# A change to a kernel

A Trainium2 kernel in Tile. Each change is traced through the code before it is run; then its result is given, and at the end why.

## The inputs

From the reference program:

~~~python
D_MODEL = 1024
BATCH = 1
SEQ = 1024
DEPTH = 1
DEC_BATCH = 8
DEC_SEQ = 16
PAST_LEN = 1024
CHUNK = 64
Q_BLOCK = 128
M_EXPAND = 2
D_INNER = M_EXPAND * D_MODEL
M_HEADDIM = 64
M_HEADS = D_INNER // M_HEADDIM
M_GROUPS = 8
M_HPG = M_HEADS // M_GROUPS
D_STATE = 128
CONV_K = 4
CONV_DIM = D_INNER + 2 * M_GROUPS * D_STATE
SSD_CHUNK = CHUNK
A_HEADS = 16
A_HEADDIM = 64
D_ATTN = A_HEADS * A_HEADDIM
IN_SIZES = (D_INNER, CONV_DIM, M_HEADS, D_ATTN, D_ATTN, D_ATTN, A_HEADS, D_ATTN, D_MODEL, D_MODEL)
D_IN = D_INNER + CONV_DIM + M_HEADS + 4 * D_ATTN + A_HEADS + 2 * D_MODEL
DN_ALPHA = (2 * DEPTH) ** 0.25
DN_BETA = (8 * DEPTH) ** -0.25
LN_EPS = 1e-5
RMS_EPS = 1e-5
kernel_name = 'hybrid_ssd_fox_stream_step'
~~~

The reference program's inputs, by name, type and shape:

~~~text
x_prompt: float32 [1, 1024, 1024]
x_sample: float32 [8, 16, 1024]
cache_k: float32 [1, 8, 1024, 16, 64]
cache_v: float32 [1, 8, 1024, 16, 64]
cache_logf: float32 [1, 8, 1024, 16]
state_ssm: float32 [1, 8, 32, 64, 128]
state_conv: float32 [1, 8, 3, 4096]
w_in: float32 [1, 1024, 12336]
conv_w: float32 [1, 4, 4096]
conv_b: float32 [1, 4096]
dt_bias: float32 [1, 32]
a_log: float32 [1, 32]
d_skip: float32 [1, 32]
mnorm_w: float32 [1, 2048]
b_f: float32 [1, 16]
b_merge: float32 [1, 2048]
w_br_m: float32 [1, 2048, 1024]
w_br_a: float32 [1, 1024, 1024]
w_out: float32 [1, 1024, 1024]
ln_g: float32 [1, 1024]
ln_b: float32 [1, 1024]
~~~

## The kernel

This version passes the check below. Parts that the changes do not touch are left out, as marked.

~~~python
from contextlib import ExitStack
import numpy as np
import concourse.bacc as bacc
import concourse.bass as bass
import concourse.tile as tile
from concourse import mybir
from concourse._compat import with_exitstack
from concourse.bass_utils import run_bass_kernel_spmd
F32 = mybir.dt.float32
F32R = mybir.dt.float32r
BF16 = mybir.dt.bfloat16
AF = mybir.ActivationFunctionType
ALU = mybir.AluOpType
PSUM = bass.MemoryType.PSUM
DRAM = bass.MemoryType.DRAM
P = 128
D = 1024
KT = 8
SEQ = 1024
NB = 8
NS = 8
T = SEQ + P
CW = 384
NCH = 3
PAD = 3
SW = 19
EPS = 1e-5
DN_ALPHA = 2.0 ** 0.25
BIG = 1.0e30
QSCALE = -0.125
GATES_SSD = 4
GATES_FOX = 4
Z0, XS0, B0, C0, DT0 = 0, 2048, 4096, 5120, 6144
Q0, K0, V0, F0, G0, MM0, MA0 = 6176, 7200, 8224, 9248, 9264, 10288, 11312
GROUP_ORDER = ("z0", "x0", "x1", "z1", "b", "c")
def in_tiles():
    order = []
    for g in range(8):
        at = {"z0": Z0 + 256 * g, "z1": Z0 + 256 * g + 128, "x0": XS0 + 256 * g, "x1": XS0 + 256 * g + 128,
              "b": B0 + 128 * g, "c": C0 + 128 * g}
        order += [(at[n], 0.5 if n[0] == "z" else None) for n in GROUP_ORDER]
    gates = [(MM0 + 128 * j, 0.5) for j in range(8)] + [(MA0 + 128 * j, 0.5) for j in range(8)]
    order += gates[:GATES_SSD]
    for hp in range(8):
        if hp:
            order.append(gates[GATES_SSD + hp - 1])
        order += [(G0 + 128 * hp, 0.5), (Q0 + 128 * hp, QSCALE), (K0 + 128 * hp, None)]
    return order + gates[GATES_SSD + 7:]
def conv_order():
    return [ct for g in range(8) for ct in (2 * g, 2 * g + 1, 16 + g, 24 + g)]
CONST_COLS = {}
# ... lines 52 to 73 left out
def masks():
    i = np.arange(P)
    st, t = i // 16, i % 16
    b4, q = i // 32, i % 16
    out = []
    for half in range(2):
        out.append(~((st[None, :] == (4 * half + b4)[:, None]) & (t[None, :] <= q[:, None])))
    out.append(i[:, None] > i[None, :])
    return np.ascontiguousarray(np.stack([np.where(m, BIG, 0.0) for m in out], 1).astype(np.float32))
class Flow:
    def __init__(self):
        self.gen, self.wait, self.later = None, 0.0, []
    def spend(self, ticks):
        self.wait -= ticks
    def start(self, gen):
        self.drain()
        self.gen, self.wait = gen, 1.0
    def step(self):
        try:
            ticks = next(self.gen)
            self.wait += ticks
        except StopIteration:
            self.gen = None
    def tick(self):
        for item in self.later[:]:
            item[0] -= 1
            if item[0] <= 0:
                self.later.remove(item)
                item[1]()
        self.wait -= 1.0
        while self.gen is not None and self.wait <= 0:
            self.step()
    def after(self, ticks, fn):
        self.later.append([ticks, fn])
    def drain(self):
        while self.gen is not None:
            self.step()
        while self.later:
            self.later.pop(0)[1]()
@with_exitstack
def trunk_step(ctx: ExitStack, tc: tile.TileContext, I, O):
    nc = tc.nc
    ve, ac, po, te, sy = nc.vector, nc.scalar, nc.gpsimd, nc.tensor, nc.sync
    dr = ctx.enter_context(tc.tile_pool(name="dr", bufs=1, space=DRAM))
    ps = ctx.enter_context(tc.tile_pool(name="ps", bufs=1, space=PSUM))
    tp_stack = ExitStack()
    pt_pool = dict.fromkeys("tyu", tp_stack.enter_context(tc.tile_pool(name="pst", bufs=1, space=PSUM)))
    cp = ctx.enter_context(tc.tile_pool(name="cp", bufs=1))
    wp = ctx.enter_context(tc.tile_pool(name="wp", bufs=2))
    flow = Flow()
    lazy = {}
    def pt(tag, name):
        return pt_pool.get(tag, ps).tile([P, 512], F32, tag=tag, name=name, bufs=lazy.get("bufs", {}).get(tag, 2))
    banks = ["d"]
    def bank(name):
        banks.append(banks.pop(0))
        return pt(banks[-1], name)
    def ch(c):
        return slice(c * CW, (c + 1) * CW)
    ym_d = dr.tile([16, P, T], F32, name="ym_d")
    ya_d = dr.tile([8, P, T], F32, name="ya_d")
    ss_d = dr.tile([8, T], F32, name="ss_d")
    rs_d = dr.tile([8, T], F32, name="rs_d")
    mn_d = dr.tile([8, 4, 2, 256], F32, name="mn_d")
    cs_d = dr.tile([P, SEQ + P], F32, name="cs_d")
    up_d = dr.tile([8, P, 768], F32, name="up_d")
    ac_d = dr.tile([32, T], F32, name="ac_d")
    rc_d = dr.tile([8, 4, 2, 256], F32, name="rc_d")
    gate_d = dr.tile([16, P, T], F32, name="gate_d")
    v_d = dr.tile([9, P, D], F32, name="v_d")
    ident = cp.tile([P, P], F32, name="ident")
    ident_bf = cp.tile([P, P], BF16, name="ident_bf")
    ckt = cp.tile([P, 8, 16], F32, name="ckt")
    dcol = cp.tile([P, 16], F32, name="dcol")
    mcol = cp.tile([P, 16], F32, name="mcol")
    bcol = cp.tile([P, 16], F32, name="bcol")
    epst = cp.tile([P, 1], F32, name="epst")
# ... lines 151 to 154 left out
    def fetch():
        if todo:
            src, scale, cols = todo.pop(0)
            i = count[0]
            count[0] += 1
            raw = wp.tile([P, 1024], F32, tag="wr", name=f"wr{i}", bufs=1)
            sy.dma_start(raw[:, :cols], src)
            raws.append((i, raw, scale, cols))
    def split(more=True):
# ... lines 164 to 166 left out
        hi = wp.tile([P, 1024], F32R, tag="wh", name=f"wh{i}")
        lo = wp.tile([P, 1024], F32R, tag="wl", name=f"wl{i}")
        with tc.high_priority(6000):
            if scale is None:
                ac.copy(hi[:, :cols], raw[:, :cols])
                lazy.get("sub", po).tensor_tensor(lo[:, :cols], raw[:, :cols], hi[:, :cols].bitcast(F32), ALU.subtract)
            else:
                ac.mul(hi[:, :cols], raw[:, :cols], scale)
# ... lines 175 to 179 left out
    def next_w():
        w = ready.pop(0)
        split()
        return w
    def passes(out, n, wcol, rhs, evac):
        for k in range(n):
            wh, wl = wcol(k)
            xh, xl = rhs(k)
            te.matmul(out, wh, xh, start=(k == 0), stop=False)
            te.matmul(out, wh, xl, start=False, stop=False)
            te.matmul(out, wl, xh, start=False, stop=(k == n - 1))
            if k == n - 1:
                evac()
            if k % 2:
                flow.tick()
    xp = ctx.enter_context(tc.tile_pool(name="xp", bufs=1))
    def x_slots(name):
        return [(xp.tile([P, KT, CW], F32R, tag=f"xhi{c}", name=f"{name}h{c}"),
                 xp.tile([P, KT, CW], F32R, tag=f"xlo{c}", name=f"{name}l{c}")) for c in range(NCH)]
    def dense(rhs, evac):
        hi, lo = next_w()
        for c in range(NCH):
            d = bank(f"d{count[0]}_{c}")[:, :CW]
            passes(d, KT, lambda k: (hi[:, k * P:(k + 1) * P], lo[:, k * P:(k + 1) * P]),
                   lambda k: (rhs[c][0][:, k, :], rhs[c][1][:, k, :]), lambda: evac(c, d))
    X = x_slots("x")
    ssd_stack = ExitStack()
    s1 = ssd_stack.enter_context(tc.tile_pool(name="s1", bufs=1))
    nacum = s1.tile([P, 9, 32], F32, name="nacum")
    wdt = s1.tile([P, 9, 32], F32, name="wdt")
    dtm = s1.tile([P, 9, 32], F32, name="dtm")
    ea = s1.tile([P, 8, 32], F32, name="ea")
    eas = s1.tile([P, 8, 32], F32, name="eas")
    xac = s1.tile([P, 32], F32, name="xac")
    ones = s1.tile([P, 32], F32, name="ones")
    cw = s1.tile([P, 32, 4], F32, name="cw")
    cb = s1.tile([P, 32], F32, name="cb")
    ncol = I["const"].shape[1]
    cst = s1.tile([P, ncol], F32, name="cst")
    ceo = s1.tile([P, 2, 4, 2, 16], F32, name="ceo")
    def C(n):
        at, w = CONST_COLS[n]
        return cst[:, at:at + w]
    pro_stack = ExitStack()
    pp = pro_stack.enter_context(tc.tile_pool(name="pp", bufs=1, side="right"))
    dbf = pp.tile([P, 48], F32, name="dbf")
    alog = pp.tile([P, 32], F32, name="alog")
    dsk = pp.tile([P, 32], F32, name="dsk")
    clf = pp.tile([P, 8, P], F32, name="clf")
    sfx = pp.tile([P, SEQ + 1], F32, name="sfx")
    nsf = pp.tile([P, SEQ], F32, name="nsf")
    catm = pp.tile([P, 9, 48], F32, name="catm")
    ff = pp.tile([16, P], F32, name="ff")
    pre = pp.tile([P, 8, 16], F32, name="pre")
    acf = pp.tile([32, T], F32, name="acf")
    cpro = pp.tile([P, I["const2"].shape[1]], F32, name="cpro")
    fones = pp.tile([P, P], F32, name="fones")
    v_stack = ExitStack()
    vp = v_stack.enter_context(tc.tile_pool(name="vp", bufs=1))
    wv = [(vp.tile([P, D], F32R, name=f"vh{k}"), vp.tile([P, D], F32R, name=f"vl{k}")) for k in range(KT)]
    def CP(n):
        at, w = CONST_COLS[n]
        return cpro[:, at:at + w]
    def load_x(c, k, n):
        ks = slice(k, k + n)
        xr = vp.tile([P, 2, CW], F32, tag="xr", name=f"xr{c}_{k}", bufs=3)
        sy.dma_start(xr[:, 0:n], I["xT"][c][:, ks, :])
        ac.copy(X[c][0][:, ks, :], xr[:, 0:n])
        ve.tensor_tensor(X[c][1][:, ks, :], xr[:, 0:n], X[c][0][:, ks, :].bitcast(F32), ALU.subtract)
    def load_wv(k, n):
        ns = slice(512 * n, 512 * n + 512)
        raw = vp.tile([P, 512], F32, tag="wvr", name=f"wvr{k}_{n}", bufs=4)
        sy.dma_start(raw[:], I["wv"][k][:, ns])
        ac.copy(wv[k][0][:, ns], raw[:])
        ve.tensor_tensor(wv[k][1][:, ns], raw[:], wv[k][0][:, ns].bitcast(F32), ALU.subtract)
    def by_tokens(d, b, k, wh, wl):
        c, js = b // 3, slice(b % 3 * P, b % 3 * P + P)
        xh, xl = X[c][0][:, k, js], X[c][1][:, k, js]
        te.matmul(d, xh, wh, start=(k == 0), stop=False)
        te.matmul(d, xh, wl, start=False, stop=False)
        te.matmul(d, xl, wh, start=False, stop=(k == KT - 1))
    def value_product(d, b, n, k):
        ns = slice(512 * n, 512 * n + 512)
        by_tokens(d[:], b, k, wv[k][0][:, ns], wv[k][1][:, ns])
    def value_out(d, b, n):
        ns = slice(512 * n, 512 * n + 512)
        vf = vp.tile([P, 512], F32, tag="vf", name=f"vf{b}_{n}", bufs=3)
        ac.copy(vf[:], d[:])
        sy.dma_start(O["v"][b][:, ns], vf[:])
        sy.dma_start(v_d[b][:, ns], vf[:])
    with tc.manual_schedule():
# ... lines 271 to 283 left out
        wd = vp.tile([P, KT, 2, 48], F32R, name="wd")
        raw = vp.tile([P, 512], F32, tag="wvr", name="wdr", bufs=4)[:, :KT * 48]
# ... lines 286 to 302 left out
        def narrow():
            for c in range(NCH):
                d = pt("d", f"dtf{c}")
                for k in range(KT):
                    xh, xl = X[c][0][:, k, :], X[c][1][:, k, :]
                    te.matmul(d[:96, :CW], wd[:, k].rearrange("p i m -> p (i m)"), xh, start=(k == 0), stop=False)
                    te.matmul(d[:96, :CW], wd[:, k].rearrange("p i m -> p (i m)"), xl, start=False, stop=(k == KT - 1))
                t = vp.tile([P, 2, CW], F32, tag="xr", name=f"dt{c}", bufs=3)[:96, 0, :]
                ac.copy(t, d[:96, :CW])
                dts.append(t)
        def narrow_out():
            for b0, n in ((0, 5), (5, 4)):
                tp = pt("t", f"dtft{b0}")[:, :96 * n]
                for b in range(b0, b0 + n):
                    te.transpose(tp[:, 96 * (b - b0):96 * (b - b0) + 96], dts[b // 3][:, b % 3 * P:b % 3 * P + P],
                                 ident[0:96, 0:96])
                tv = tp.rearrange("p (b i c) -> p b i c", i=2, c=48)
                ub = u[:, b0:b0 + n, :]
                ve.tensor_tensor(ub, tv[:, :, 0, :], dbf[:, None, :].to_broadcast([P, n, 48]), ALU.add)
                ve.tensor_tensor(ub, ub, tv[:, :, 1, :], ALU.add)
        u = pp.tile([P, 9, 48], F32, name="u")
# ... lines 324 to 337 left out
    spa = ssd_stack.enter_context(tc.tile_pool(name="spa", bufs=1, reuse_waits="tile"))
    def tables():
# ... lines 340 to 352 left out
        e, s, s2, pl = (pp.tile([P, W9], F32, name=n) for n in ("e", "s", "s2", "pl"))
# ... lines 354 to 401 left out
        ma = pp.tile([P, 8, 32], F32, name="ma")
# ... lines 403 to 432 left out
    def conv_dense(ct, name, sconv, nconv):
        out, raws_ = [], []
        def evac(c, d):
            raw = spa.tile([P, PAD + 256 + 8 * SW], F32, tag="raw", name=f"raw{name}_{c}", bufs=5)
            acc = spa.tile([P, CW], F32, tag="acc", name=f"acc{name}_{c}", bufs=16)
# ... lines 438 to 462 left out
    def silu_dense(pool, tag, name, bufs, whole=None):
        out = []
        def evac(c, d):
            if whole is None:
                z = pool.tile([P, CW], F32, tag=tag, name=f"{name}_{c}", bufs=bufs)[:]
            else:
                z = whole[:, ch(c)]
            ac.activation(z, d, AF.Tanh)
            ve.scalar_tensor_tensor(z, z, 1.0, d, ALU.add, ALU.mult)
            out.append(z)
        dense(X, evac)
        return out
    def group_dense(g):
        sconv = spa.tile([P, 4, 24], F32, tag="sconv", name=f"sconv{g}", bufs=2)
        nconv = spa.tile([P, 4, 27], F32, tag="nconv", name=f"nconv{g}", bufs=2)
# ... lines 478 to 488 left out
    def group(g, r):
        sp = lazy["spb"]
        xs, z, Bf, Cf = [r["x0"], r["x1"]], [r["z0"], r["z1"]], r["b"], r["c"]
        s0 = sp.tile([P, 8, 256], F32, tag="s0", name=f"s0_{g}", bufs=1)
        sy.dma_start(s0[:], I["state_ssm"][g])
        hs = slice(4 * g, 4 * g + 4)
        Y = 2.25
        st = {"S": None}
        xdt, wx, bt, Sb, mm, ces, yps, cbms = {}, {}, {}, {}, {}, {}, {}, {}
        sqs = sp.tile([P, 3, CW], F32, tag="sqs", name=f"sqs{g}", bufs=1)
        def transp(b):
# ... lines 500 to 504 left out
            xdt[b] = sp.tile([P, 4, 64], F32, tag="xdt", name=f"xdt{g}_{b}", bufs=4)
            wx[b] = sp.tile([P, 4, 64], F32, tag="wx", name=f"wx{g}_{b}", bufs=4)
            bt[b] = sp.tile([P, P], F32, tag="bt", name=f"bt{g}_{b}", bufs=3)
# ... lines 508 to 513 left out
            parts = sp.tile([P, 768], F32R, tag="parts", name=f"parts{g}", bufs=1)
# ... lines 515 to 521 left out
        def stack():
            stk = sp.tile([112, 4, 384], F32R, tag="stk", name=f"stk{g}", bufs=1)
            src = up_d[g].rearrange("(q i t) c -> i t q c", q=4, i=2)
            for i in range(2):
                for r, (b0, w0) in enumerate(((0, 256), (0, 512), (128, 256))):
                    rows_ = slice(64 * i + 16 * r, 64 * i + 16 * r + 16)
                    sy.dma_start(stk[rows_, :, 0:128].bitcast(F32), src[i][:, :, b0:b0 + 128])
                    sy.dma_start(stk[rows_, :, 128:384].bitcast(F32), src[i][:, :, w0:w0 + 256])
            return stk
        def cbt(c):
            cbp = pt("t" if c else "y", f"cb{g}_{c}")
            for j in range(3):
                js = slice(j * P, (j + 1) * P)
                te.matmul(cbp[:, js], Bf[c][:, js], Cf[c][:, js], start=True, stop=True)
            cbm = sp.tile([P, 3, P], F32, tag="cbm", name=f"cbm{g}_{c}", bufs=2)
            n = 3 if c < 2 else 2
            ve.tensor_tensor(cbm[:, :n, :], cbp[:, :n * P].rearrange("p (j l) -> p j l", j=n),
                             C("tri")[:, None, :].to_broadcast([P, n, P]), ALU.mult)
            if c == 2:
                ve.tensor_tensor(cbm[:, 2, :], cbp[:, 256:CW], C("bd"), ALU.mult)
            cbms[c] = cbm
        def states(c):
# ... lines 544 to 551 left out
            for b, dv in zip(blks, dS):
                Sb[b] = S = st["S"]
                Sn = sp.tile([P, 4, 64], F32, tag="S", name=f"S{g}_{b}", bufs=4)
# ... lines 555 to 560 left out
        def rows(c, i):
            for e in range(2):
                h = 4 * g + 2 * i + e
                ce = sp.tile([P, CW], F32, tag="ce", name=f"ce{c}_{h}", bufs=4)
                sy.dma_start(ce[:], ac_d[h:h + 1, ch(c)].to_broadcast([P, CW]))
                ces[c, 2 * i + e] = ce
        def decay(c, i):
            w = CW if c < 2 else 256
            for e in range(2):
                h = 4 * g + 2 * i + e
                m = sp.tile([P, 3, P], F32, tag="m", name=f"m{c}_{h}", bufs=4)
# ... lines 572 to 578 left out
                ve.tensor_tensor(m[:], m[:], cbms[c][:], ALU.mult)
                po.tensor_tensor(ce[:, :w], ce[:, :w], Cf[c][:, :w], ALU.mult)
                mm[c, 2 * i + e] = m
        def readout(c, i):
# ... lines 583 to 596 left out
            yt = sp.tile([P, CW], F32, tag="yt", name=f"yt{g}_{c}_{i}", bufs=2)
            ve.scalar_tensor_tensor(yt[:], xs[i][c][:], dcol[:, 2 * g + i:2 * g + i + 1], yp[:, :CW],
                                    ALU.mult, ALU.add)
            zc = z[i][c]
            po.tensor_tensor(zc, zc, yt[:], ALU.mult)
            sy.dma_start(ym_d[2 * g + i][:, ch(c)], zc)
            if i == 0:
                ac.activation(sqs[:, c, :], zc, AF.Square)
            else:
                ac.activation(yt[:], zc, AF.Square)
                po.tensor_tensor(sqs[:, c, :], sqs[:, c, :], yt[:], ALU.add)
        def sample_out():
            cv = Cf[2][:, 256:].rearrange("p (j i w) -> p j i w", j=4, i=2)
            for i in range(2):
                po.tensor_copy(ceo[:, i, :, i, :], cv[:, :, i, :])
            yo = pt("u", f"yo{g}")
            for i in range(2):
# ... lines 614 to 617 left out
            yos = sp.tile([P, 4, 64], F32, tag="yos", name=f"yos{g}", bufs=1)
# ... lines 619 to 621 left out
        def sample_decay(q):
            sv = s0[:].rearrange("p b (h d) -> p b h d", h=4)
            for bb in range(2 * q, 2 * q + 2):
                po.tensor_tensor(sv[:, bb], sv[:, bb],
                                 eas[:, bb, hs][:, :, None].to_broadcast([P, 4, 64]), ALU.mult)
        def sample_state(h, i, stk):
            sv = s0[:].rearrange("p (h q i) c -> p h i q c", h=2, i=2)
            up = pt("ut"[i], f"up{g}_{h}_{i}")
            rows_ = slice(64 * i, 64 * i + 48)
            for q in range(2):
                te.matmul(up[:, 256 * q:256 * q + 256], stk[rows_, 2 * h + q, 0:128],
                          stk[rows_, 2 * h + q, 128:384], start=True, stop=True)
            part = sv[:, h, i]
            ve.tensor_tensor(part, part, up[:].rearrange("p (q c) -> p q c", q=2), ALU.add)
# ... lines 636 to 670 left out
        sy.dma_start(O["ssm_p"][g], st["S"][:])
        pss = pt("y" if g < 7 else "t", f"ss{g}")
        for c in range(NCH):
            te.matmul(pss[32 * c:32 * c + 32, :CW], ones[:], sqs[:, c, :], start=True, stop=True)
        srow = sp.tile([P, CW], F32, tag="yt", name=f"srow{g}", bufs=2)
# ... lines 676 to 678 left out
    def gate_dense(j, pool, tag, bufs):
        def evac(c, d):
            t = pool.tile([P, CW], F32, tag=tag, name=f"gate{j}_{c}", bufs=bufs)
            ac.activation(t[:], d, AF.Tanh, bias=bcol[:, j:j + 1])
            sy.dma_start(gate_d[j][:, ch(c)], t[:])
        dense(X, evac)
    def halves(c):
        n = CW if c < 2 else 256
        return slice(0, n), slice(c * CW, c * CW + n)
    def gate_and_q(hp):
        fp = lazy["f0"] if hp % 2 == 0 else lazy["fp"]
        r = {}
        gs = r["gs"] = (fp if hp % 2 == 0 else lazy["fq"]).tile([P, T], F32, tag="gs", name=f"gs{hp}", bufs=1)
        silu_dense(fp, None, None, None, whole=gs)
        qh = r["qh"] = fp.tile([P, SEQ], F32R, tag="qh", name=f"qh{hp}", bufs=1)
        ql = r["ql"] = fp.tile([P, SEQ], F32R, tag="ql", name=f"ql{hp}", bufs=1)
        qbd = r["qbd"] = fp.tile([P, 8, 2, 16], F32, tag="qbd", name=f"qbd{hp}", bufs=1)
        po.memset(qbd[:], 0.0)
        def evac_q(c, d):
            a, b = halves(c)
            ac.copy(qh[:, b], d[:, a])
            ve.tensor_tensor(ql[:, b], d[:, a], qh[:, b].bitcast(F32), ALU.subtract)
            if c == 2:
                for e in range(2):
                    hr = slice(64 * e, 64 * e + 64)
                    ac.copy(qbd[hr, :, e, :], d[hr, 256:].rearrange("p (b w) -> p b w", w=16))
        dense(X, evac_q)
        return r
    def keys(hp, r):
        fp = lazy["fp"]
        kh = r["kh"] = fp.tile([P, SEQ], F32R, tag="kh", name=f"kh{hp}", bufs=1)
        kl = r["kl"] = fp.tile([P, SEQ], F32R, tag="kl", name=f"kl{hp}", bufs=1)
        knew = r["knew"] = fp.tile([P, P], F32, tag="knew", name=f"knew{hp}", bufs=2)
        def evac_k(c, d):
            a, b = halves(c)
            kf = fp.tile([P, CW], F32, tag="kv1", name=f"kf{hp}_{c}", bufs=3)
            ac.copy(kf[:], d)
            sy.dma_start(O["k"][hp][:, ch(c)], kf[:])
            if c == 2:
                po.tensor_copy(knew[:], kf[:, 256:])
            ac.copy(kh[:, b], d[:, a])
            ve.tensor_tensor(kl[:, b], d[:, a], kh[:, b].bitcast(F32), ALU.subtract)
        dense(X, evac_k)
        return r
    kvs = []
    EXT = {"b": 64, "a": 64, "c": 96}
    def load(what, hp, half, i):
        if hp < 8:
            t = lazy["fp"].tile([P, 4, 512], F32, tag="kv", name=f"{what}c{hp}_{half}_{i}", bufs=3)
            ac.dma_start(t[:], I["cache_" + what][hp, half, i])
            kvs.append(t)
    def pair(hp, r):
        fp, fq = lazy["fp"], lazy["fq"]
        X_ = mybir.AxisListType.X
        gs, qh, ql, qbd, kh, kl, knew = (r[n] for n in ("gs", "qh", "ql", "qbd", "kh", "kl", "knew"))
        vt = fp.tile([P, 9, P], F32, tag="vt", name=f"vt{hp}", bufs=1)
        S, mb, ext = {}, {}, lazy["ext"]
        diag = mask_bf[:, 2:3, :].to_broadcast([P, 2, P])
        def load_vt():
            sy.dma_start(vt[:], v_d[:, :, P * hp:P * hp + P].rearrange("b p d -> p b d"))
        def rows_of(j):
            if j == 0:
                S[0] = S[1, "t"][:, :, 4:6, :]
                return
            tag, n = ("st6", 6) if j == 2 else ("st8", 8)
            t = S[j, "t"] = fp.tile([P, 2, n, 256], F32, tag=tag, name=f"st{hp}_{j}", bufs=1)
            S[j] = t[:, :, 0:2 * j + 2, :]
        def scores(j, i):
            if i == 0:
                rows_of(j)
            last = i == j
            if last:
                po.memset(S[j][:, :, 2 * i + 1, 0:P], BIG)
            ps2 = lazy["sp2"].tile([P, 2, 512], F32, tag="s2", name=f"s{hp}_{j}_{i}", bufs=2)
            for x in range(2):
                ks = slice((2 * i + x) * P, (2 * i + x + 1) * P)
                q0 = P if last and x else 0
                qs = slice(256 * j + q0, 256 * j + 256)
                for at, (kk, qq) in enumerate(((kh, qh), (kh, ql), (kl, qh))):
# ... lines 758 to 761 left out
            for x in range(2):
                kb, q0 = 2 * i + x, P if last and x else 0
                for e in range(2):
                    ac.activation(S[j][:, e, kb, q0:], ps2[:, e, 256 * x + q0:256 * x + 256], AF.Identity,
                                  bias=ckt[:, kb, 2 * hp + e:2 * hp + e + 1])
                if last:
                    w = S[j][:, :, kb, q0:q0 + P]
                    po.tensor_tensor(w, w, diag, ALU.add)
        def least(j, i):
            if i == 0:
                S[j, "f"] = fp.tile([P, 2, 2, 256], F32, tag="fold", name=f"fm{hp}_{j}", bufs=1)
                if j:
                    return
            f = S[j, "f"][:]
            if i:
                f = f.rearrange("p k e q -> p e k q")
                ve.tensor_tensor(f, S[j][:, :, 0:2, :] if i == 1 else f, S[j][:, :, 2 * i:2 * i + 2, :], ALU.min)
            if i == j:
                a, b = (S[0][:, :, 0, :], S[0][:, :, 1, :]) if j == 0 else (S[j, "f"][:, 0], S[j, "f"][:, 1])
                ve.tensor_tensor(S[j, "f"][:, 0], a, b, ALU.min)
        def turn(f, out, op, name):
            t = fp.tile([P, 512], F32, tag="turn", name=f"t{name}", bufs=1)
            ve.transpose(t[:], f)
            ve.tensor_reduce(out, t[:].rearrange("p (b k) -> p b k", k=32), X_, op)
        def across(at, m, op, name):
            tp = pt("u" if name == "ma_" else "y", f"ac{name}{hp}")
            te.transpose(tp[:, :P], ext[:], ident[:])
            row = fq.tile([P, 32], F32, tag="row", name=f"row{name}{hp}", bufs=2)
            rs = slice(at, at + m)
            ve.tensor_reduce(row[rs, :], tp[rs, :P].rearrange("p (g q) -> p q g", g=4), X_, op)
            return row[rs, :]
        def mins(j, at, unit):
            c0 = EXT[unit] + 16 * at
            turn(S[j, "f"][:, 0].rearrange("p e q -> p (e q)"), ext[:, c0:c0 + 16], ALU.min, f"m{hp}_{j}")
        def share(unit, js):
            n, j0 = len(js), js[0]
            row = across(EXT[unit], 16 * n, ALU.min, f"m{unit}_")
            sy.dma_start(mn_d[hp, j0:j0 + n].rearrange("j e (b q) -> (j e b) q", q=32), row)
            t = fp.tile([P, 2 if unit == "a" else 1, 2, 256], F32, tag="mb" if unit == "b" else "mb2",
                        name=f"mb{hp}_{unit}", bufs=1)
            sy.dma_start(t[:, 0:n], mn_d[hp, j0:j0 + n].rearrange("j e q -> (j e q)")[None].to_broadcast([P, 512 * n]))
            for i, j in enumerate(js):
                mb[j] = t[:, i]
        def less(j, part, parts):
            n = 2 * j + 2
            k0, k1 = n * part // parts, n * (part + 1) // parts
            w = S[j][:, :, k0:k1, :]
            ve.tensor_tensor(w, w, mb[j][:, :, None, :].to_broadcast([P, 2, k1 - k0, 256]), ALU.subtract)
        def weights(j, part, parts):
            n = 2 * j + 2
            w = S[j][:, :, n * part // parts:n * (part + 1) // parts, :]
            ac.activation(w, w, AF.Exp, scale=-1.0)
        def values(*js):
            o = pt("u", f"o{hp}_{js[0]}")
            for at, j in reversed(list(enumerate(js))):
                n = 2 * j + 2
                for kb in range(n):
                    q0 = P if kb == n - 1 else 0
                    for e in range(2):
                        te.matmul(o[64 * e:64 * e + 64, 256 * at + q0:256 * at + 256],
                                  vt[:, kb, 64 * e:64 * e + 64], S[j][:, e, kb, q0:256],
                                  start=(kb == 0), stop=(kb == n - 1))
            qs = slice(256 * js[0], 256 * js[0] + 256 * len(js))
            ve.tensor_tensor(gs[:, qs], gs[:, qs], o[:, :256 * len(js)], ALU.mult)
        def fold(j):
            s, n = S[j], j + 1
            while n > 1:
                h = 2 * (n // 2)
                ve.tensor_tensor(s[:, :, 0:h, :], s[:, :, 0:h, :], s[:, :, 2 * n - h:2 * n, :], ALU.add)
                n -= h // 2
            f = S[j, "f"] = fp.tile([P, 2, 2, 256], F32, tag="fold", name=f"fs{hp}_{j}", bufs=1)
            ve.tensor_tensor(f[:, 0], s[:, :, 0, :], s[:, :, 1, :], ALU.add)
        def sums(j):
            fold(j)
            turn(S[j, "f"][:, 0].rearrange("p e q -> p (e q)"), ext[:, 16 * j:16 * j + 16], ALU.add, f"s{hp}_{j}")
        def turned(prob, name):
            PT = fp.tile([P, 9, P], F32, tag="PT", name=f"PT{name}", bufs=1)
            tp = lazy["sp2"].tile([P, 8, P], F32, tag="s2", name=f"tp{name}", bufs=2)
            tn = pt("y", f"tn{name}")
            for b in range(9):
                te.transpose(tp[:, b, :] if b < 8 else tn[:, :P], prob[:, b * P:(b + 1) * P], ident[:])
            ac.copy(PT[:, 0:8, :], tp[:])
            ac.copy(PT[:, 8, :], tn[:, :P])
            return PT
        st = {}
        biases = {}
        def s_bias(half):
            r0 = hp * 16 + half * 8
            t = biases[half] = fq.tile([P, T], F32, tag="sbias", name=f"sb{hp}_{half}", bufs=1)
            ac.dma_start(t[:], cs_d[r0:r0 + 8, None, :].to_broadcast([8, 16, T]))
        def s_scores(half):
            prob = fp.tile([P, T], F32, tag="prob", name=f"ps{hp}_{half}", bufs=1)
            mn = fp.tile([P, 4], F32, tag="mn", name=f"mns{hp}_{half}", bufs=2)
            sums = fp.tile([P, 1], F32, tag="ssum", name=f"ssum{hp}_{half}", bufs=2)
            old = lazy["sp2"].tile([P, 2, 512], F32, tag="s2", name=f"ss{hp}_{half}", bufs=2)
# ... lines 857 to 865 left out
            for j in range(4):
                te.matmul(new[32 * j:32 * j + 32, :P], qls[j], knew[:], start=False, stop=True)
            for at, (ks, src) in enumerate(((slice(0, SEQ), old[:].rearrange("p i k -> p (i k)")),
                                            (slice(SEQ, T), new[:, :P]))):
                ve.tensor_tensor_reduce(prob[:, ks], src, biases[half][:, ks], scale=1.0, scalar=3.0e38,
                                        op0=ALU.add, op1=ALU.min, accum_out=mn[:, at:at + 1])
            ve.tensor_tensor(mn[:, 3:4], mn[:, 0:1], mn[:, 1:2], ALU.min)
            st[half] = dict(prob=prob, sums=sums, mn=mn)
        def s_weights(half):
            s = st[half]
            ac.activation(s["prob"][:], s["prob"][:], AF.Exp, bias=s["mn"][:, 3:4], scale=-1.0, accum_out=s["sums"][:])
        def s_values(half, part):
            s = st[half]
            if part == 0:
                s["o"] = pt("y", f"so{hp}_{half}")
            vc = kvs.pop(0)
            for kb in range(4 * part, (4, 9)[part]):
                for j in range(4):
                    rhs = vc[:, j, (kb % 4) * P:(kb % 4) * P + P] if kb < 8 else vt[:, 8, :]
                    te.matmul(s["o"][32 * j:32 * j + 32, :P], s["PT"][:, kb, 32 * j:32 * j + 32], rhs,
                              start=(kb == 0), stop=(kb == 8))
        def s_norm(half):
            s = st[half]
            ve.reciprocal(s["sums"][:], s["sums"][:])
            s["os"] = fq.tile([P, P], F32, tag="os", name=f"os{hp}_{half}", bufs=1)
            ve.tensor_scalar(s["os"][:], s["o"][:, :P], s["sums"][:, 0:1], None, ALU.mult)
        def s_out(half):
            tp = pt("u", f"sot{hp}_{half}")
            te.transpose(tp[:, :P], st[half]["os"][:], ident[:])
            tv = tp[:, :P].rearrange("p (b e q) -> p b e q", b=4, e=2)
            gv = gs[:, SEQ + 64 * half:SEQ + 64 * half + 64].rearrange("p (b q) -> p b q", b=4)
            for e in range(2):
                hr = slice(64 * e, 64 * e + 64)
                ve.tensor_tensor(gv[hr], gv[hr], tv[hr, :, e, :], ALU.mult)
        def turn_s(half):
            st[half]["PT"] = turned(st[half]["prob"], f"s{hp}_{half}")
        def norms():
            row = across(0, 64, ALU.add, "s")
            ve.reciprocal(row, row)
            sy.dma_start(rc_d[hp].rearrange("j e (b q) -> (j e b) q", q=32), row)
        def norm_rows():
            rb = S["rb"] = fq.tile([P, 4, 256], F32, tag="rb", name=f"rb{hp}", bufs=1)
            for e in range(2):
                sy.dma_start(rb[64 * e:64 * e + 64], rc_d[hp][:, e, :][None].to_broadcast([64, 4, 256]))
        def normed():
            po.tensor_tensor(gs[:, :SEQ], gs[:, :SEQ], S["rb"][:].rearrange("p j q -> p (j q)"), ALU.mult)
        def store():
            ac.dma_start(ya_d[hp], gs[:])
        before = lazy.pop("after", None)
        lazy["after"] = (lambda: s_out(1), norms, norm_rows, normed, store)
        def last(i):
            if before:
                before[i]()
        plan = [
            (0.0, 2.6, (scores, 3, 0), (scores, 3, 1), (least, 3, 0), (s_bias, 0)),
            (2.0, 0.0, (load_vt,)),
            (3.2, 0.2, (last, 0)),
            (5.0, 0.2, (last, 1)),
            (5.4, 0.0, (least, 3, 1)),
            (6.0, 2.4, (scores, 3, 2), (scores, 3, 3)),
            (8.0, 0.0, (last, 2)),
            (9.4, 0.0, (least, 3, 2)),
            (11.0, 0.0, (least, 3, 3), (mins, 3, 0, "b")),
            (12.0, 2.6, (scores, 2, 0), (scores, 2, 1), (last, 3)),
            (15.4, 0.0, (least, 2, 0), (least, 2, 1)),
            (18.6, 0.2, (share, "b", (3,)), (last, 4)),
            (20.0, 3.4, (scores, 2, 2), (s_scores, 0)),
            (23.0, 0.0, (least, 2, 2), (mins, 2, 0, "c")),
            (25.5, 0.0, (load, "v", hp, 0, 1)),
            (27.1, 0.0, (s_weights, 0)),
            (30.3, 0.2, (share, "c", (2,)), (less, 3, 0, 4), (less, 3, 1, 4)),
            (31.1, 0.0, (weights, 3, 0, 4), (less, 3, 2, 4), (less, 3, 3, 4)),
            (31.9, 0.0, (weights, 3, 1, 4)),
            (32.7, 1.2, (turn_s, 0)),
            (33.3, 0.0, (weights, 3, 2, 4)),
            (34.7, 0.0, (weights, 3, 3, 4)),
            (35.4, 0.0, (less, 2, 0, 3), (less, 2, 1, 3), (less, 2, 2, 3)),
            (35.8, 8.0, (values, 3), (sums, 3), (s_values, 0, 0), (s_values, 0, 1), (s_norm, 0)),
            (37.2, 0.0, (weights, 2, 0, 3), (load, "k", hp, 1, 0)),
            (38.4, 0.0, (weights, 2, 1, 3)),
            (39.8, 0.0, (weights, 2, 2, 3), (load, "k", hp, 1, 1), (s_bias, 1)),
            (45.7, 4.4, (values, 2), (scores, 1, 0), (scores, 1, 1), (least, 1, 0)),
            (46.0, 0.0, (load, "v", hp, 1, 0)),
            (49.4, 0.0, (least, 1, 1), (mins, 1, 1, "a")),
            (51.8, 0.8, (scores, 0, 0)),
            (53.0, 0.0, (least, 0, 0), (mins, 0, 0, "a")),
            (54.2, 2.6, (s_scores, 1)),
            (61.7, 0.2, (share, "a", (0, 1))),
            (62.1, 0.0, (s_weights, 1)),
            (62.6, 0.0, (load, "v", hp, 1, 1)),
            (63.8, 0.2, (sums, 2), (s_out, 0)),
            (66.4, 1.2, (turn_s, 1)),
            (68.2, 0.0, (less, 1, 0, 2), (less, 1, 1, 2), (less, 0, 0, 1)),
            (69.0, 0.0, (weights, 1, 0, 2), (load, "k", hp + 1, 0, 0)),
            (70.4, 0.0, (weights, 1, 1, 2)),
            (71.8, 0.0, (weights, 0, 0, 1)),
            (74.8, 7.4, (values, 0, 1), (sums, 1), (s_values, 1, 0), (s_values, 1, 1), (sums, 0), (s_norm, 1), (load, "k", hp + 1, 0, 1)),
            (81.0, 0.0, (load, "v", hp + 1, 0, 0)),
            (83.0, 0.0),
        ]
# ... lines 966 to 973 left out
    TICK = 1.04
# ... lines 975 to 979 left out
    lazy["f0"] = fox_stack.enter_context(tc.tile_pool(name="f0", bufs=1, side="right", reuse_waits="tile"))
    lazy["spb"] = ssd_stack.enter_context(tc.tile_pool(name="spb", bufs=1, reuse_waits="tile"))
# ... lines 982 to 987 left out
    r = gate_and_q(0)
# ... lines 989 to 991 left out
    def rms():
        ssr = lazy["fp"].tile([P, CW], F32, tag="kv1", name="ssr", bufs=3)[:, 0:72]
        sy.dma_start(ssr, ss_d[:].rearrange("g t -> (g t)").rearrange("(p j) -> p j", p=P))
        ac.activation(ssr, ssr, AF.Sqrt, bias=epst[:], scale=1.0 / 256)
        ve.reciprocal(ssr, ssr)
        sy.dma_start(rs_d[:].rearrange("g t -> (g t)").rearrange("(p j) -> p j", p=P), ssr)
    lazy["rms"] = rms
    ps_stack = ExitStack()
    lazy["sp2"] = pt_pool["y"] = pt_pool["u"] = ps_stack.enter_context(tc.tile_pool(name="sp2", bufs=1, space=PSUM, reuse_waits="tile"))
    lazy["bufs"] = dict(y=1, u=1)
    lazy["sub"] = ve
    lazy["fq"] = fq = fox_stack.enter_context(tc.tile_pool(name="fq", bufs=1, side="right", reuse_waits="tile"))
    fp_stack = ExitStack()
    lazy["fp"] = fp = fp_stack.enter_context(tc.tile_pool(name="fp", bufs=1, reuse_waits="tile"))
    load("k", 0, 0, 0)
    load("k", 0, 0, 1)
    load("v", 0, 0, 0)
    mask_bf = fp.tile([P, 3, P], BF16, name="mask_bf")
    mk = fq.tile([P, 3, P], F32, tag="sbias", name="mk", bufs=1)
    lazy["ext"] = fq.tile([P, P], F32, name="ext")
    po.memset(lazy["ext"][:], 0.0)
    sy.dma_start(mk[:], I["masks"])
    po.tensor_copy(mask_bf[:], mk[:])
    with tc.manual_schedule():
        r = keys(0, r)
        for hp in range(1, 8):
            flow.start(pair(hp - 1, r))
            gate_dense(GATES_SSD + hp - 1, fp, "kv1", 3)
            r = keys(hp, gate_and_q(hp))
        flow.start(pair(7, r))
        for j in range(GATES_SSD + 7, GATES_SSD + 7 + GATES_FOX):
            gate_dense(j, fp, "kv1", 3)
        flow.drain()
    fp_stack.close()
    mg = ExitStack()
    m2 = ExitStack()
    mp = m2.enter_context(tc.tile_pool(name="mp", bufs=1, reuse_waits="tile"))
    accp = mg.enter_context(tc.tile_pool(name="accp", bufs=1, reuse_waits="tile"))
    acc = accp.tile([P, 8, T], F32, name="acc")
    ma_stack = ExitStack()
    ap = ma_stack.enter_context(tc.tile_pool(name="ap", bufs=1, reuse_waits="tile"))
    def load_rows(src_y, kts, slots, norm, first=(mp, "rsb"), early=1, delay=0, pace=3):
        rb, ys, kts = {}, {}, list(kts)
        def send(kt):
            ys[kt] = mp.tile([P, T], F32, tag="yr", name=f"yr{norm}{kt}", bufs=4)
            sy.dma_start(ys[kt][:], src_y[kt])
            g = kt // 2
            if norm and g not in rb:
                pool, tag = (mp, "rsb") if rb else first
                rb[g] = pool.tile([P, T], F32, tag=tag, name=f"rsb{kt}", bufs=1)
                sy.dma_start(rb[g][:], rs_d[g:g + 1, :].to_broadcast([P, T]))
        for kt in kts[:early]:
            send(kt)
        yield delay
        for i, kt in enumerate(kts):
# ... lines 1047 to 1049 left out
            if norm:
                ve.scalar_tensor_tensor(y[:], y[:], mcol[:, kt:kt + 1], rb[kt // 2][:], ALU.mult, ALU.mult)
            for c in range(NCH):
                h, l = slots[c][0][:, i, :], slots[c][1][:, i, :]
# ... lines 1054 to 1056 left out
    def a_slots(name):
        return [(ap.tile([P, 4, CW], F32R, tag=f"ahi{c}", name=f"{name}h{c}"),
                 ap.tile([P, 4, CW], F32R, tag=f"alo{c}", name=f"{name}l{c}")) for c in range(NCH)]
    def quarter(slots, evac):
        for u in range(4):
            wh, wl = next_w()
            for jj in range(2):
                for c in range(NCH):
                    d = bank(f"dq{count[0]}_{jj}_{c}")[:, :CW]
                    at = jj * 512
                    passes(d, 4, lambda k: (wh[:, at + k * P:at + k * P + P], wl[:, at + k * P:at + k * P + P]),
                           lambda k: (slots[c][0][:, k, :], slots[c][1][:, k, :]),
                           lambda: evac(2 * u + jj, c, d))
    def whole(slots, evac):
        for j in range(8):
            dense(slots, lambda c, d: evac(j, c, d))
    A0 = a_slots("ya0")
    with tc.manual_schedule():
        flow.start(load_rows(ym_d, range(0, 4), A0, 1, (lazy["f0"], "gs"), 4, 5, 2))
        flow.step()
        after = lazy.pop("after")
# ... lines 1078 to 1083 left out
    pt_pool.update(dict.fromkeys("tyu", ctx.enter_context(
        tc.tile_pool(name="psm", bufs=1, space=PSUM, reuse_waits="tile"))))
# ... lines 1086 to 1092 left out
    fox_stack.close()
    lazy["sub"] = po
    flow.drain()
    A1 = a_slots("ya1")
    flow.start(load_rows(ym_d, range(12, 16), A1, 1))
    whole(B0s, lambda j, c, d: ve.tensor_tensor(acc[:, j, ch(c)], acc[:, j, ch(c)], d, ALU.add))
    flow.drain()
    gt = {}
    def gate_in(j, c):
        t = mp.tile([P, CW], F32, tag="gt", name=f"g{j}_{c}", bufs=4)
        sy.dma_start(t[:], gate_d[j][:, ch(c)])
        return t
    def evac_m(j, c, d):
        a = acc[:, j, ch(c)]
        t = gate_in(j, c)
        ve.tensor_tensor(a, a, d, ALU.add)
        ve.scalar_tensor_tensor(a, t[:], 1.0, a, ALU.add, ALU.mult)
# ... lines 1110 to 1113 left out
    def evac_a(j, c, d):
        a = acc[:, j, ch(c)]
        t = gate_in(8 + j, c)
        ve.scalar_tensor_tensor(t[:], t[:], 1.0, d, ALU.add, ALU.mult)
        po.tensor_tensor(a, a, t[:], ALU.add)
    ma_stack.close()
    op = mg.enter_context(tc.tile_pool(name="op", bufs=1, reuse_waits="tile"))
    wo = []
    def load_wo():
        for k in range(2, 8):
            raw = op.tile([P, 1024], F32, tag="wor", name=f"wor{k}", bufs=2)
            hi = op.tile([P, 1024], F32R, name=f"woh{k}")
            lo = op.tile([P, 1024], F32R, name=f"wol{k}")
            sy.dma_start(raw[:], I["w_out"][k])
            yield 6
            ac.mul(hi[:], raw[:], 0.5)
            ve.scalar_tensor_tensor(lo[:], raw[:], 0.5, hi[:].bitcast(F32), ALU.mult, ALU.subtract)
            wo.append((hi, lo))
            yield 6
    flow.start(load_wo())
    whole(B1s, evac_a)
    flow.drain()
    last_w = ready.pop(0)
# ... lines 1137 to 1139 left out
    gb = xp.tile([P, 2, D], F32, tag="xhi2", name="gb")
    sy.dma_start(gb[:, 0, :], I["ln_g"].to_broadcast([P, D]))
    sy.dma_start(gb[:, 1, :], I["ln_b"].to_broadcast([P, D]))
    for c in range(NCH):
        uh = xp.tile([P, 8, CW], F32R, tag=f"xhi{c % 2}", name=f"uh{c}")
        ul = xp.tile([P, 8, CW], F32R, tag=f"xlo{c % 2}", name=f"ul{c}")
        xr = xp.tile([P, 3, D], F32, tag="xlo2", name=f"xres{c}")
# ... lines 1147 to 1153 left out
        def product(j, n, at):
            w = width[j]
            ns, js = slice(w * n, w * n + w), slice(j * P, (j + 1) * P)
            if at == 0:
                ds[j, n] = bank(f"out{3 * c + j}_{n}")
            d = ds[j, n]
            (wh, wl), k = wo[at], rows_of_wo[at]
            te.matmul(d[:, :w], uh[:, k, js], wh[:, ns], start=(at == 0), stop=False)
            te.matmul(d[:, :w], uh[:, k, js], wl[:, ns], start=False, stop=False)
            te.matmul(d[:, :w], ul[:, k, js], wh[:, ns], start=False, stop=(at == 7))
# ... lines 1164 to 1167 left out
        for j in range(3):
            b, w = 3 * c + j, width[j]
            r = mp.tile([P, T], F32, tag="yr", name=f"r{b}", bufs=4)
            st = op.tile([P, 4, 6], F32, tag="st", name=f"st{b}", bufs=2)
            mv = op.tile([P, 4], F32, tag="mv", name=f"mv{b}", bufs=2)
# ... lines 1173 to 1189 left out
def host_inputs(a):
    f = {k: np.asarray(v) for k, v in a.items()}
    c = np.ascontiguousarray
    I = {}
# ... lines 1194 to 1197 left out
    def cols(m, at, n=P):
        return m[:, at:at + n].reshape(-1, P, n).transpose(1, 0, 2).reshape(P, -1)
# ... lines 1200 to 1202 left out
    def quarter(m):
        return [np.concatenate([cols(m, P * (2 * u)), cols(m, P * (2 * u + 1))], 1) for u in range(4)]
    def half(m):
        return [cols(m, P * j) for j in range(8)]
# ... lines 1207 to 1230 left out
OUTS = {"y": (T, D), "k": (8, P, T), "v": (9, P, D), "logf": (P, 9, 16), "ssm_p": (8, P, 256),
# ... lines 1232 to 1235 left out
    def heads(m):
        m = m.reshape(8, 2, 64, T).transpose(3, 0, 1, 2).reshape(T, 16, 64)
        return c(m[:SEQ][None, None]), c(m[SEQ:].reshape(1, 8, 16, 16, 64))
# ... lines 1239 to 1250 left out
def kernel(**inputs):
    arrays = host_inputs(inputs)
    nc = bacc.Bacc("TRN2", target_bir_lowering=False, num_devices=1, dynamic_dma_scratch_size=1024)
    I = {n: nc.dram_tensor(f"in_{n}", a.shape, mybir.dt.from_np(a.dtype), kind="ExternalInput").ap()
         for n, a in arrays.items()}
    O = {n: nc.dram_tensor(f"out_{n}", s, F32, kind="ExternalOutput").ap() for n, s in OUTS.items()}
    with tile.TileContext(nc) as tc:
        trunk_step(tc, I, O)
    r = run_bass_kernel_spmd(nc, [{f"in_{n}": a for n, a in arrays.items()}], core_ids=[0])
    return host_outputs({n: r.results[0][f"out_{n}"] for n in OUTS})
~~~

## The check

Each version is built for the chip and then run in the instruction-level simulator with its race detector on. The run must end, and the outputs must be finite and agree with the reference within bounds. A version can fail by a data race, a semaphore race, a deadlock, NaN or inf, wrong values, a read of memory that it has not written, or a refusal by the build. The simulator fills memory that was never written with NaN and refuses most reads of bytes that still belong to an earlier tile. Tile gives a tile its slot at its first write; tiles of one tag take their slots in the order in which the code first writes them, while other ready work may be reordered; a deadlock over slots is found when the kernel is built.

## Change 1, to the kernel above

~~~diff
--- before.py
+++ after.py
@@ -44,7 +44,7 @@
     for hp in range(8):
         if hp:
             order.append(gates[GATES_SSD + hp - 1])
-        order += [(G0 + 128 * hp, 0.5), (Q0 + 128 * hp, QSCALE), (K0 + 128 * hp, None)]
+        order += [(Q0 + 128 * hp, QSCALE), (G0 + 128 * hp, 0.5), (K0 + 128 * hp, None)]
     return order + gates[GATES_SSD + 7:]
 def conv_order():
     return [ct for g in range(8) for ct in (2 * g, 2 * g + 1, 16 + g, 24 + g)]
@@ -685,11 +685,9 @@
     def halves(c):
         n = CW if c < 2 else 256
         return slice(0, n), slice(c * CW, c * CW + n)
-    def gate_and_q(hp):
+    def q_and_gate(hp):
         fp = lazy["f0"] if hp % 2 == 0 else lazy["fp"]
         r = {}
-        gs = r["gs"] = (fp if hp % 2 == 0 else lazy["fq"]).tile([P, T], F32, tag="gs", name=f"gs{hp}", bufs=1)
-        silu_dense(fp, None, None, None, whole=gs)
         qh = r["qh"] = fp.tile([P, SEQ], F32R, tag="qh", name=f"qh{hp}", bufs=1)
         ql = r["ql"] = fp.tile([P, SEQ], F32R, tag="ql", name=f"ql{hp}", bufs=1)
         qbd = r["qbd"] = fp.tile([P, 8, 2, 16], F32, tag="qbd", name=f"qbd{hp}", bufs=1)
@@ -703,6 +701,8 @@
                     hr = slice(64 * e, 64 * e + 64)
                     ac.copy(qbd[hr, :, e, :], d[hr, 256:].rearrange("p (b w) -> p b w", w=16))
         dense(X, evac_q)
+        gs = r["gs"] = (fp if hp % 2 == 0 else lazy["fq"]).tile([P, T], F32, tag="gs", name=f"gs{hp}", bufs=1)
+        silu_dense(fp, None, None, None, whole=gs)
         return r
     def keys(hp, r):
         fp = lazy["fp"]
@@ -908,7 +908,7 @@
             for e in range(2):
                 sy.dma_start(rb[64 * e:64 * e + 64], rc_d[hp][:, e, :][None].to_broadcast([64, 4, 256]))
         def normed():
-            po.tensor_tensor(gs[:, :SEQ], gs[:, :SEQ], S["rb"][:].rearrange("p j q -> p (j q)"), ALU.mult)
+            ve.tensor_tensor(gs[:, :SEQ], gs[:, :SEQ], S["rb"][:].rearrange("p j q -> p (j q)"), ALU.mult)
         def store():
             ac.dma_start(ya_d[hp], gs[:])
         before = lazy.pop("after", None)
@@ -917,18 +917,18 @@
             if before:
                 before[i]()
         plan = [
-            (0.0, 2.6, (scores, 3, 0), (scores, 3, 1), (least, 3, 0), (s_bias, 0)),
-            (2.0, 0.0, (load_vt,)),
+            (0.0, 2.6, (scores, 3, 0), (scores, 3, 1), (least, 3, 0)),
             (3.2, 0.2, (last, 0)),
             (5.0, 0.2, (last, 1)),
             (5.4, 0.0, (least, 3, 1)),
             (6.0, 2.4, (scores, 3, 2), (scores, 3, 3)),
             (8.0, 0.0, (last, 2)),
+            (9.0, 0.0, (s_bias, 0)),
             (9.4, 0.0, (least, 3, 2)),
             (11.0, 0.0, (least, 3, 3), (mins, 3, 0, "b")),
-            (12.0, 2.6, (scores, 2, 0), (scores, 2, 1), (last, 3)),
-            (15.4, 0.0, (least, 2, 0), (least, 2, 1)),
-            (18.6, 0.2, (share, "b", (3,)), (last, 4)),
+            (12.0, 2.6, (scores, 2, 0), (scores, 2, 1)),
+            (15.4, 0.0, (least, 2, 0), (least, 2, 1), (last, 3)),
+            (18.6, 0.2, (share, "b", (3,)), (load_vt,)),
             (20.0, 3.4, (scores, 2, 2), (s_scores, 0)),
             (23.0, 0.0, (least, 2, 2), (mins, 2, 0, "c")),
             (25.5, 0.0, (load, "v", hp, 0, 1)),
@@ -985,7 +985,7 @@
     flow.start(group(7, r))
     for j in range(GATES_SSD):
         gate_dense(j, spa, "z", 9)
-    r = gate_and_q(0)
+    r = q_and_gate(0)
     flow.drain()
     ssd_stack.close()
     tp_stack.close()
@@ -1017,7 +1017,7 @@
         for hp in range(1, 8):
             flow.start(pair(hp - 1, r))
             gate_dense(GATES_SSD + hp - 1, fp, "kv1", 3)
-            r = keys(hp, gate_and_q(hp))
+            r = keys(hp, q_and_gate(hp))
         flow.start(pair(7, r))
         for j in range(GATES_SSD + 7, GATES_SSD + 7 + GATES_FOX):
             gate_dense(j, fp, "kv1", 3)
~~~

### Trace

1. The diff, hunk by hunk.
- `in_tiles`: the weight order per head pair becomes Q, G, K instead of G, Q, K. Scales travel with their entries.
- `gate_and_q` becomes `q_and_gate`: `qh`, `ql`, `qbd` and `dense(X, evac_q)` come first; the `gs` tile (tag "gs", bufs 1, pool `f0` or `fq`) and `silu_dense` come after.
- `normed`: the multiply over `gs[:, :SEQ]` moves from `po` to `ve`.
- `plan`: `s_bias, 0` moves from 0.0 to 9.0; `load_vt` from 2.0 to 18.6; `last, 3` from 12.0 to 15.4; the entry `(last, 4)` at 18.6 is replaced by `(load_vt,)`.
- Two call sites take the new name.

2. Does each dense product still receive its own weights? `next_w` pops `ready` in the order of `in_tiles`. For hp=0 after the SSD gates, the list gives Q0, G0, K0, and the code calls `dense(X, evac_q)`, then `silu_dense`, then `keys(0, r)`. For hp=1 it gives gate 4, Q1, G1, K1; the calls are `gate_dense(4)`, q, gate, keys. For hp=7 it is gate 10, Q7, G7, K7. `QSCALE` sits with Q and 0.5 with G. The host packing is left out, but both orders come from the same list function. The pairing holds.

3. Are any names used before they exist? `qh`, `ql`, `qbd` are allocated before `evac_q` uses them; `gs` is allocated before `whole=gs`. `r` still has the keys "gs", "qh", "ql", "qbd" when `pair` unpacks it, and `keys` adds the rest. Both calls of the old name are renamed. Nothing is dangling.

4. Do the earlier q writes collide with the running pair? During `pair(1)`, `q_and_gate(2)` writes `qh` in `f0`; its previous holder is `qh0`, last read by `pair(0)`, which `flow.start` drained. `pair(1)` reads its `qh` from `fp`. At hp=3 the tile goes to `fp`, whose holder `qh1` belongs to the drained `pair(1)`. At hp=7 it is again `fp`, against hp 5. The parity separates them, and the waits for the slots are Tile's.

5. Could the `gs` slot deadlock, since readers of `gs(hp-2)` run inside the next pair? `gs2` takes the slot of `gs0`. Accessors of `gs0` that are traced late are `before[0]` (`s_out(1)`) and `before[3]` (`normed`) in `pair(1)`. Each dense gives 3 chunks × 4 ticks = 12 ticks. In `pair(1)` the first gate dense uses ticks 1 to 12, q 13 to 24, and the silu evacuation comes at about tick 28. Before the change it came at about tick 16, which with roughly 11.6 units of plan cost is near 26 to 27 plan units. `last, 3` now lies at 15.4, long before the new, later gate write. The executor's arithmetic is partly left out, but the order of these marks has grown safer. No cycle is seen.

6. Is `normed` legal on VectorE? Its operands are `gs` and `rb`, both F32 in SBUF with all 128 partitions, and shapes 1024 by 1024. `rb` is written by two DMAs in `norm_rows`, called as `last, 2` at 8.0; the multiply at 15.4 waits for both through Tile's dependencies. The start quadrants are equal, so the Vector page's hazard for inputs in different quadrants does not arise. The engine change closes.

7. Is `vt` ready for its readers? The first is `values, 3` at 35.8, and `s_values` at the same entry reads `vt[:, 8, :]`. `load_vt` at 18.6 is issued earlier in code order, and its slot was last read by `values(0, 1)` and `s_values` of the drained pair. `v_d` was written in the prologue. `vt` closes.

8. Is `biases[0]` set before `s_scores(0)`? `s_bias, 0` is at 9.0 and `s_scores, 0` at 20.0. The tag "sbias" has one slot, previously `biases[1]` of the preceding pair, or `mk` for hp=0, whose only reader is the `po.tensor_copy` traced before the loop. This also closes.

9. What does the missing `(last, 4)` remove? `last(i)` runs `before[i]()`, and `lazy["after"] = (lambda: s_out(1), norms, norm_rows, normed, store)`, so index 4 is `store`: `ac.dma_start(ya_d[hp], gs[:])`. Reading the new plan from 0.0 to 83.0 gives `last, 0` at 3.2, `last, 1` at 5.0, `last, 2` at 8.0 and `last, 3` at 15.4. No entry with 4 remains.

10. Does anything else write those rows? In `pair(1)`, `before` is the tuple from `pair(0)`, popped from `lazy`, and it is overwritten by a new tuple; once the generator ends nothing refers to it. The same holds in `pair(2)` up to `pair(7)`, so the stores of hp 0 to 6 are never issued. After the loop, `after = lazy.pop("after")` holds only `pair(7)`'s tuple; its calls are in lines left out, and can write at most `ya_d[7]` through that closure. Among printed lines `ya_d` has no other writer. The plan's executor is also left out and unchanged; in the passing version `last, 4` was an explicit plan item, which leaves no visible role for a second store.

11. Who reads `ya_d`? It is declared `dr.tile([8, P, T], ...)`, and `load_rows` takes `src_y` and does `sy.dma_start(ys[kt][:], src_y[kt])`. The printed calls name `ym_d`; those that fill `B0s` and `B1s` are left out. `whole(B1s, evac_a)` combines a product with gates 8 + j, the `MA0` attention gates, so the attention rows must be read back from the store that holds them. Each row `ya_d[kt]` for kt 0 to 6 is 128 × 1152 floats that no instruction wrote. The DMA would read the fill, NaN; `yr` feeds the split halves and the matmuls, and through them `acc` and y.

12. Weighing. The reorderings of weights, `gs`, `vt`, `sbias` and `normed` all close. The lost `store` is independent of the schedule: seven of eight head pairs never reach DRAM. The forecast is a failure at the first read-back of a `ya_d` row, which is memory never written; NaN in y would be the same fault seen later.

Verdict before the run: it reads memory that it has not written, or goes out of bounds (chance of passing: 3 in 100).

### Result

The version produced NaN or inf.

~~~text
NonfiniteError: ya_d_70 has 147456 nan elements, 100%
~~~

## Trying a fix

Steps 9 to 11 found this fault: `(last, 4)` left the plan, so `store` never ran. The message's 147456 elements are one 128 × 1152 row of `ya_d`, all NaN. The repair must issue that store after `(last, 3)` and before `gs` is reused.

~~~diff
--- before.py
+++ after.py
@@ -929,5 +929,5 @@
             (12.0, 2.6, (scores, 2, 0), (scores, 2, 1)),
             (15.4, 0.0, (least, 2, 0), (least, 2, 1), (last, 3)),
-            (18.6, 0.2, (share, "b", (3,)), (load_vt,)),
+            (18.6, 0.2, (share, "b", (3,)), (last, 4), (load_vt,)),
             (20.0, 3.4, (scores, 2, 2), (s_scores, 0)),
             (23.0, 0.0, (least, 2, 2), (mins, 2, 0, "c")),
~~~

The store returns to its old mark of 18.6, after `normed` at 15.4, so each row of `ya_d` is written from a finished `gs`. The next write to that `gs` slot now follows the whole q product, later than in the passing version, so a deadlock over the slot is unlikely. No tile or pool grows. The remaining risk is a fault in the moved `load_vt` or `s_bias` that the NaN hid. Chance of passing: 91 in 100.

The patched version passed the check.

The run confirms the restored store, with the rest of the change in place; it was not run on a chip. The patch cures the fault and takes back only the removal of `(last, 4)`. The entry at 15.4, after `(last, 3)`, would be another place (not run). "`store` never ran" is too wide: that holds for head pairs 0 to 6, while the tuple of `pair(7)` goes to left-out lines.

## Why change 1 failed

The rule comes from the code and the check: a DRAM row must be written before it is read, and the simulator fills unwritten memory with NaN. Before the change, the plan held every index of the tuple in `lazy["after"]`, 0 to 4, so each pair finished the one before it. A chip is harmed too, since by the code the attention results of seven head pairs never leave `gs`. Its bytes would be whatever DRAM held (not run).

The trace in hindsight. The cause was reached, but the forecast class was not the one reported: step 12 put the unwritten read first and NaN as "the same fault seen later", while the checker reported the NaN already in the `ya_d` data, before y. Steps 9 and 10 decided the case.

One detail is false: step 6 gives "shapes 1024 by 1024", but `gs[:, :SEQ]` and the view of `rb` are each 128 × 1024. They still match, so its conclusion stands. Step 5 rested partly on the left-out executor, step 10 on the left-out calls after the loop, and step 11 on the left-out `load_rows` calls that read `ya_d`. The patched version passes with the same Q-then-gate order.

To carry over. When entries of a hand-written schedule that runs callbacks by index are moved, check that every index whose work is still needed still occurs, and that each DRAM row read later still has its store.
